# A change to a kernel

A Trainium2 kernel in raw Bass. Each change is traced through the code before it is run; then its result is given, and at the end why.

## The inputs

From the reference program:

~~~python
D_MODEL = 1024
BATCH = 1
SEQ = 256
DEPTH = 2
CHUNK = 64
Q_BLOCK = 128
N_MIXERS = 2
ATTN_HEADS = 8
ATTN_HEAD_DIM = D_MODEL // (2 * ATTN_HEADS)
ALIBI_MAX_BIAS = 8.0
MLSTM_INNER = 2 * D_MODEL
MLSTM_HEADS = 4
MLSTM_HEAD_DIM = MLSTM_INNER // MLSTM_HEADS
MLSTM_CONV = 4
QKV_BLOCK = 4
FFN_DENSE = ((8 * D_MODEL // 3 + 127) // 128) * 128
N_EXPERTS = 8
TOP_K = 2
FFN_EXPERT = 7 * D_MODEL // 2
N_ATTN_LAYERS = (DEPTH + 1) // 2
N_MLSTM_LAYERS = DEPTH // 2
NORM_EPS = 1e-6
kernel_name = 'hybrid_diffattn_mlstm_moe_trunk'
_drawn_inputs = setup_inputs
def setup_inputs(seed: int = 0) -> dict:
    key = jax.random.key(seed)
    ks = jax.random.split(key, 32)
    f32 = jnp.float32
    D, NA, NM = D_MODEL, N_ATTN_LAYERS, N_MLSTM_LAYERS
    DI, NH, DA = MLSTM_INNER, MLSTM_HEADS, ATTN_HEAD_DIM
    G = DI // QKV_BLOCK
    def nrm(k, shape, scale):
        return jax.random.normal(k, shape, f32) * scale
    b_gate = jnp.concatenate([nrm(ks[19], (NM, NH), 0.1),
                              jnp.linspace(3.0, 6.0, NH, dtype=f32)[None, :] + nrm(ks[20], (NM, NH), 0.1)], axis=-1)
    return {
        'x': nrm(ks[0], (BATCH, SEQ, D), 1.0),
        'c': nrm(ks[1], (BATCH, D), 1.0),
        'mod_w': nrm(ks[2], (DEPTH, D, 6 * D), D ** -0.5),
        'mod_b': nrm(ks[3], (DEPTH, 6 * D), 0.02),
        'norm_g': 1.0 + nrm(ks[4], (DEPTH, 4, D), 0.05),
        'attn_w_in': nrm(ks[5], (NA, D, 3 * D), D ** -0.5),
        'attn_w_out': nrm(ks[6], (NA, D, D), D ** -0.5),
        'attn_lambda': nrm(ks[7], (NA, 4, DA), 0.1),
        'attn_subln': 1.0 + nrm(ks[8], (NA, 2 * DA), 0.05),
        'ffn_w_gate': nrm(ks[9], (NA, D, FFN_DENSE), D ** -0.5),
        'ffn_w_up': nrm(ks[10], (NA, D, FFN_DENSE), D ** -0.5),
        'ffn_w_down': nrm(ks[11], (NA, FFN_DENSE, D), FFN_DENSE ** -0.5),
        'mlstm_w_in': nrm(ks[12], (NM, D, 2 * DI), D ** -0.5),
        'mlstm_conv_w': nrm(ks[13], (NM, MLSTM_CONV, DI), MLSTM_CONV ** -0.5),
        'mlstm_conv_b': nrm(ks[14], (NM, DI), 0.02),
        'mlstm_w_q': nrm(ks[15], (NM, G, QKV_BLOCK, QKV_BLOCK), QKV_BLOCK ** -0.5),
        'mlstm_w_k': nrm(ks[16], (NM, G, QKV_BLOCK, QKV_BLOCK), QKV_BLOCK ** -0.5),
        'mlstm_w_v': nrm(ks[17], (NM, G, QKV_BLOCK, QKV_BLOCK), QKV_BLOCK ** -0.5),
        'mlstm_w_gate': nrm(ks[18], (NM, 3 * DI, 2 * NH), (3 * DI) ** -0.5),
        'mlstm_b_gate': b_gate,
        'mlstm_skip': 1.0 + nrm(ks[21], (NM, DI), 0.05),
        'mlstm_norm': 1.0 + nrm(ks[22], (NM, DI), 0.05),
        'mlstm_w_out': nrm(ks[23], (NM, DI, D), DI ** -0.5),
        'moe_w_router': nrm(ks[24], (NM, D, N_EXPERTS), D ** -0.5),
        'moe_b_router': nrm(ks[25], (NM, N_EXPERTS), 0.01),
        'moe_w_gate': nrm(ks[26], (NM, N_EXPERTS, D, FFN_EXPERT), D ** -0.5),
        'moe_w_up': nrm(ks[27], (NM, N_EXPERTS, D, FFN_EXPERT), D ** -0.5),
        'moe_w_down': nrm(ks[28], (NM, N_EXPERTS, FFN_EXPERT, D), FFN_EXPERT ** -0.5),
    }
def setup_inputs(seed=0):
    import zlib
    import numpy as np
    out = dict(_drawn_inputs(seed))
    spreads = {}
    factors = {}
    for name, (base, spread) in spreads.items():
        noise = np.random.default_rng([zlib.crc32(name.encode()), seed]).standard_normal(out[name].shape)
        drawn = base * np.exp(spread * noise) if base else spread * noise
        out[name] = __import__('jax').numpy.asarray(drawn.astype(out[name].dtype))
    for name, factor in factors.items():
        out[name] = (out[name] * factor).astype(out[name].dtype)
    return out
~~~

## The kernel

This version passes the check below. Parts that the changes do not touch are left out, as marked.

~~~python
from collections import namedtuple
from contextlib import ExitStack
from functools import partial
import concourse.bass as bass
from concourse import mybir
ALU = mybir.AluOpType
ACT = mybir.ActivationFunctionType
F32 = mybir.dt.float32
I32 = mybir.dt.int32
U32 = mybir.dt.uint32
AX_X = mybir.AxisListType.X
P = 128
D = 1024
KT = D // P
S = 256
TT = S // P
HEADS, HD, DA = 8, 128, 64
FF = ((8 * D // 3 + 127) // 128) * 128
FT = FF // P
INNER = 2 * D
IT = INNER // P
MH, MD = 4, 512
MK = MD // P
CONV = 4
E = 8
FE = 7 * D // 2
ET = FE // P
CHUNK = 64
BDS = 3
EPS = 1e-6
LAMBDA_INIT = 0.2
BIG = 1e30
MOD_ENDS = (4, 12, 24)
MOD_PARTS = {0: (0, 4, 12), 1: (0, 12)}
EARLY = 4
SLOTS = 7
SLOT = 4096
WC = 512
PROBS = 3
TURNED = 4
DK = SLOT // D
DOWN_CHUNKS = [2, 2, 2, 4, 4, 4, 4]
PAIRS = FT // 2
KEPT = 4
UB = 4
MODS = {0: [[4], [5], [6, 7], [8, 9], [10, 11], []], 1: [[0, 1, 2], [3, 4, 5], [6, 7], [8, 9], [10, 11], []]}
def chunk_plan():
    up = lambda m, j, n=WC: (m, j * WC, n, "pe")
    mod = lambda layer, j: (f"mod{layer}", j * WC, WC, "dve")
    plan = [mod(0, j) for j in range(4)]
    for j in range(6):
        plan += [up("attn_in", j)] + [mod(0, m) for m in MODS[0][j]]
    plan += [("attn_out", k, DK, "pe") for k in range(0, KT, DK)]
    for j in range(6):
        n = min(WC, FF - j * WC)
        plan += [up("gate", j, n), up("up", j, n)] + [mod(1, m) for m in MODS[1][j]]
    k = 0
    for n in DOWN_CHUNKS:
        plan.append(("down", k, n, "pe"))
        k += n
    plan += [up("mlstm_in", j) for j in range(8)]
    plan += [("mlstm_out", k, DK, "pe") for k in range(0, IT, DK)]
    return plan
PLAN = chunk_plan()
NPRE = len(PLAN)
# ... lines 66 to 72 stand in the diff
FILLS["ffn"] = FILLS["attn"] + 12 + 2 * HEADS + 2 + KT // 2 + KT // 2
FILLS["down"] = FILLS["ffn"] + FT + 2
FILLS["x_m"] = FILLS["down"] + KT // 2
FILLS["cell"] = FILLS["x_m"] + IT // 2 + 3 * IT // 2
FILLS["moe"] = FILLS["cell"] + 6 * MH + 2 + KT // 2 + 2
AHEAD = 3
def fills_after_x(p):
    return FILLS["x_m"] + p + 1 + 3 * max(p - AHEAD, 0)
STAGES = {1: "ffn", 2: "x_m", 3: "moe"}
def fills_after_z(h):
    return FILLS["cell"] + (6 * h + 2 if h else 3)
EJ = FE // WC
FIRST = E - 1
RANKS = [0] + [(i + 1) // 2 if i % 2 else E - i // 2 for i in range(1, E)]
STEP = WC // P
WIDTHS = [P // 2] + list(range(P, S + 1, 16))
COARSE = [P // 2, P, P + P // 2, S]
HALF = P // 2
THIRD = RANKS.index(3)
GROUPS = [[RANKS.index(r) for r in places] for places in ([1, 3, 5, 7], [2, 4, 6])]
WIDE_WIDTHS = list(range(P, S + 1, 16))
CHAIN_WIDTHS = [204, 172]
QUARTER = P // 4
SLIM_FROM = [2, 1]
SLIM_PLACES = [places[first] for places, first in zip(GROUPS, SLIM_FROM)]
DC = 2 * WC
HK = KT // 2
ROUNDS = [(0, DC), (DC, DC), (2 * DC, DC), (3 * DC, WC)]
LAST = len(ROUNDS) - 1
ORDER = [[1, 3, 0, 0, 2, 2, 0, 0, 2, 2, 0, 3, 0, 1, 1, 0, 1, 3, 3], [1, 0, 0, 1, 0, 1, 0, 0, 1, 2, 0, 0, 2, 2, 2]]
BASE = HALF * 3
Unit = namedtuple("Unit", "member round part wide double first fill fills silu turn down downs")
Extra = namedtuple("Extra", "kind at half fill")
def chunk_parts(double, part="both"):
    halves = range(2) if double else range(1)
    return [(p, half) for p in ("gate", "up") if part in (p, "both") for half in halves]
def down_parts(u):
    if u.part == "gate":
        return []
    return [("down", 0), ("down", 1)] if u.double else [("down", 0)]
def chunk_place(part, half, first, double):
    n = DC if double else WC
    if part == "down":
        return None, None, first // WC + half
    return (slice(HK * half, HK * (half + 1)) if double else slice(0, KT)), slice(first, first + n), None
FIRST_PARTS = [(r, part, half) for r, (first, n) in enumerate(ROUNDS) for part, half in chunk_parts(n == DC)]
FIRST_PARTS += [(j, "down", 0) for j in range(EJ)]
FIRST_AT = {part: c for c, part in enumerate(FIRST_PARTS)}
def plan_groups():
    fill = silu = turn = down = 0
    plans, extras = [], []
    for g, places in enumerate(GROUPS):
        order = []
        for s, i in enumerate(ORDER[g]):
            seen = ORDER[g][:s].count(i)
            order.append((i, seen, "both") if i else (0, seen // 2, ("gate", "up", "both")[seen % 2 + seen // (2 * LAST) * 2]))
        assert [ORDER[g].count(i) for i in range(len(places))] == [2 * LAST + 1] + [len(ROUNDS)] * (len(places) - 1)
        assert order[0][0] and order[-1][0]
        n = len(order)
        wide_end = order.index((0, LAST, "both")) + 1
        later = {s: [] for s in range(n + 1)}
        later[wide_end + 1] += [("turn", st, half) for st in range(TT) for half in range(2)]
        for t in range(TT):
# ... lines 136 to 140 left out
        for s in range(n + 1):
            if s < n:
                i, r, part = order[s]
                wide, double = i == 0, r < LAST
                units.append(Unit(i, r, part, wide, double, r * DC, fill, STEP if wide else 2 if double else 1, silu, turn, down,
                                  0 if part == "gate" else STEP if wide else 1))
                fill += units[-1].fills
                silu += 0 if part == "up" else STEP if wide else 1
# ... lines 149 to 181 left out
def ring_place(c):
    return c - sum(x < c for x in ASIDE)
AnyCounts = namedtuple("AnyCounts", "full silu hidden down")
def any_counts():
    counts = [AnyCounts(0, 0, 0, 0)]
    for units in UNITS:
        for u in units:
            tiles = 2 * STEP if u.double else STEP
# ... lines 190 to 201 left out
def trunk(nc, a, out):
    with ExitStack() as ctx:
# ... lines 204 to 207 left out
        ring = sb("ring", [P, SLOTS, SLOT])
# ... lines 209 to 269 left out
        rank_at = sb("rank_at", [P, E])
        key_at = sb("key_at", [P, E])
        per_e = sb("per_e", [P, E, 6])
        arena = sb("arena", [P, 17712])
        at = [0]
        def area(n, first=None):
            if first is not None:
                at[0] = first
            at[0] += n
            assert at[0] <= 17712, at[0]
            return arena[:, at[0] - n:at[0]]
        xn = area(2048, 0).rearrange("p (t d) -> p t d", t=TT)
        gated = xn
        halves = [slice(0, D // 2), slice(D // 2, D)]
        mod_acc = area(1024).rearrange("p (b n) -> p b n", b=2)
        squared = [flat_h[:, D:D + 512], flat_h[:, D + 512:2 * D], mod_acc[:, 0], mod_acc[:, 1]]
        mod_rows = area(P)
        after_acc = at[0]
        rows = area(3 * P, after_acc).rearrange("p (r n) -> p r n", r=3)
        qT = area(2048, after_acc + 3 * P).rearrange("p (k s) -> p k s", k=KT)
        kT = area(2048).rearrange("p (k s) -> p k s", k=KT)
        v_nat = area(2048).rearrange("p (t d) -> p t d", t=TT)
        o_nat = area(2048).rearrange("p (t d) -> p t d", t=TT)
        probs_at = at[0]
        probs = area(PROBS * 2 * 384).rearrange("p (b c n) -> p b c n", b=PROBS, c=2)
        aT = area(2 * 384).rearrange("p (b n) -> p b n", b=2)
        oT = area(2048).rearrange("p (k s) -> p k s", k=KT)
        dist = area(384)
        lam_in = area(4 * DA).rearrange("p (i n) -> p i n", i=4)
        table_rows = o_nat[:, 0, :]
        block_rows = o_nat[:, 1, 0:512]
        router_rows = oT.rearrange("p k s -> p (k s)")[:, 0:D]
        hid = area(FT * S, after_acc).rearrange("p (k s) -> p k s", k=FT)
        row_sums_at = at[0]
        row_sums = area(4 * PAIRS * P).rearrange("p (i s n) -> p i s n", s=4, n=P)
        col_sums = area(2 * 3 * 512).rearrange("p (b s n) -> p b s n", b=2, n=512)
        early_rows = arena[:, row_sums_at:row_sums_at + 6 * 512].rearrange("p (b s n) -> p b s n", b=2, n=512)
        fold = area(4 * 3 * IT * 2 * MH, probs_at).rearrange("p (o k n) -> p o k n", o=4, n=2 * MH)
        spreads = area(4 * P).rearrange("p (o g i) -> p o g i", o=4, i=4)
        PAD = CONV - 1
        xm = area(IT * (S + PAD), 0).rearrange("p (k s) -> p k s", k=IT)
        xc = area(IT * S).rearrange("p (k s) -> p k s", k=IT)
        k_in = area(IT * S).rearrange("p (k s) -> p k s", k=IT)
        v_in = area(TT * INNER).rearrange("p (t d) -> p t d", t=TT)
        m_share = at[0]
        bd = area(BDS * 3 * P, m_share).rearrange("p (b m o) -> p b m o", b=BDS, m=3)
        dw = area(2 * 384, m_share).rearrange("p (b n) -> p b n", b=2)
        gates_T = area(S, m_share)
        xg = area(KT * S, 2048).rearrange("p (k s) -> p k s", k=KT)
        eh = area(ET * S).rearrange("p (k s) -> p k s", k=ET)
        ye = area(TT * D).rearrange("p (t d) -> p t d", t=TT)
        hx = ye
        last_gate = eh.rearrange("p k s -> p (k s)")[:, ET * S - D:ET * S]
        y_sum = area(TT * D).rearrange("p (t d) -> p t d", t=TT)
        scat_sel = area(2 * TT * S)
        logits_T = scat_sel[:, 0:S]
        scat = scat_sel[:, 0:TT * S].rearrange("p (t s) -> p t s", t=TT)
        sel = scat_sel[:, TT * S:2 * TT * S].rearrange("p (t s) -> p t s", t=TT)
        selw = area(TT * S).rearrange("p (t s) -> p t s", t=TT)
        pairs = area(2 * E * E).rearrange("p (b i e) -> p b i e", b=2, i=E)
        keys = area(E)
        ranks = area(E)
        placed = area(2 * E).rearrange("p (b e) -> p b e", b=2)
# ... lines 333 to 339 stand in the diff
        xq = area(KT * 448, 2048).rearrange("p (k s) -> p k s", k=KT)
        ehw = [area(STEP * S).rearrange("p (k s) -> p k s", k=STEP), scat_sel.rearrange("p (k s) -> p k s", k=STEP)]
        hn = area(2 * WC).rearrange("p (b n) -> p b n", b=2)
        ehn = area(2 * WC).rearrange("p (b n) -> p b n", b=2)
        ytw = area(KT * S)
        yn = area(3 * WC).rearrange("p (i n) -> p i n", i=3)
        scat_w = selw
        scat_n = area(3 * S).rearrange("p (i s) -> p i s", i=3)
        assert at[0] <= 13312
        xa = area(KT * 624, 2048).rearrange("p (k s) -> p k s", k=KT)
        ya = area(KT * 624).rearrange("p (k s) -> p k s", k=KT)
        tiles_of = lambda v: [v[:, i * S:(i + 1) * S] for i in range(v.shape[1] // S)]
        eha = [tiles_of(area(STEP * S)) + tiles_of(scat_sel), tiles_of(flat_t(yw[:, :, :]))]
        eha.append(tiles_of(scratch[:, TT * S:D]) + tiles_of(selw.rearrange("p t s -> p (t s)")) + tiles_of(area(S))
                   + tiles_of(arena[:, 16896:16896 + 3 * S]))
        assert at[0] <= 13312 and len(eha[2]) == 2 * STEP
        any_hid = lambda u: eha[2 if u.wide else u.turn % 2]
        any_flat = xa.rearrange("p k s -> p (k s)")
        any_yw = any_flat[:, 0:TT * D].rearrange("p (t d) -> p t d", t=TT)
        any_selw = any_flat[:, TT * D:TT * D + TT * S].rearrange("p (t s) -> p t s", t=TT)
        any_scat = any_flat[:, TT * D + TT * S:TT * D + 2 * TT * S].rearrange("p (t s) -> p t s", t=TT)
        sel_a = scratch[:, 0:TT * S].rearrange("p (t s) -> p t s", t=TT)
        last_gated = [scratch, arena[:, 2048:2048 + D]]
        selw_w = ytw[:, 0:TT * S].rearrange("p (t s) -> p t s", t=TT)
        selw_n = ytw[:, TT * S:TT * S + TT * 3 * P].rearrange("p (t i s) -> p t i s", t=TT, i=3)
        sel_g = scratch[:, 0:TT * 448].rearrange("p (t s) -> p t s", t=TT)
        ps = ctx.enter_context(nc.psum_tensor("ps", [P, 8, 512], F32))
        cA, cB, cC = 0, P, 2 * P
        conv_w = lambda j, t: vecs[:, cA + j * IT + t:cA + j * IT + t + 1]
        conv_b = lambda t: vecs[:, cA + 64 + t:cA + 65 + t]
        skip = lambda t: vecs[:, cA + 80 + t:cA + 81 + t]
        norm_m = lambda t: vecs[:, cA + 96 + t:cA + 97 + t]
        c_cols = vecs[:, cB:cB + KT]
        norm_g = lambda layer, i: vecs[:, cB + 8 + (layer * 4 + i) * KT:cB + 8 + (layer * 4 + i + 1) * KT]
        subln = vecs[:, cB + 72:cB + 73]
        mod_b = vecs[:, cC:cC + 96].rearrange("p (l n) -> p l n", l=2)
        consts = sem("consts")
        x_loaded = sem("x_loaded")
        rows_loaded = sem("rows_loaded")
        rows_clear = sem("rows_clear")
        lam_loaded = sem("lam_loaded")
        small_loaded = sem("small_loaded")
        landed = [sem(f"landed{s}") for s in range(SLOTS)]
        pe_read = sem("pe_read")
        freed = sem("freed")
        aside_landed = [sem(f"aside_landed{i}") for i in range(len(ASIDE))]
        u_full = sem("u_full")
        u_free = sem("u_free")
        dstep = sem("dstep")
        astep = sem("astep")
        pstep = sem("pstep")
        cond_ready = sem("cond_ready")
        scale_ready = sem("scale_ready")
        tables_loaded = sem("tables_loaded")
        tables_turned = sem("tables_turned")
        tables_ready = sem("tables_ready")
        acc_ready = sem("acc_ready")
        mod_summed = sem("mod_summed")
        mod_rows_ready = sem("mod_rows_ready")
        mod_turned = sem("mod_turned")
        first_low = sem("first_low")
        first_high = sem("first_high")
        x_new = sem("x_new")
# ... lines 403 to 520 left out
        def slot_up(s, n=WC):
            k = min(KT, SLOT // n)
# ... lines 523 to 558 left out
        def expert_chunk(sp, e, c):
# ... lines 560 to 565 left out
            ks, columns, _ = chunk_place(part, half, first, n == DC)
            src = up_rows(part, e, ks, columns)
            if c in ASIDE:
                parts = aside[ASIDE.index(c)]
                n = HK // len(parts)
                for i, dst in enumerate(parts):
                    sp.dma_start(dst, src[:, i * n:(i + 1) * n]).then_inc(aside_landed[ASIDE.index(c)], 16)
            else:
                sp.dma_start(slot_up(s, n), src).then_inc(landed[s], 16)
        def group_chunk(sp, e, u, part, half, c):
# ... lines 576 to 579 left out
            else:
                sp.dma_start(slot_up(s, DC if u.double else WC), up_rows(part, e, ks, columns)).then_inc(landed[s], 16)
        def sp_program(sp):
# ... lines 583 to 591 left out
            for c in [c for c in range(EC) if c not in ASIDE]:
                sp.wait_ge(freed, ring_place(c) + 1)
                expert_chunk(sp, FIRST, c)
                if ring_place(c) == SLOTS - 1:
                    for c in ASIDE:
# ... lines 597 to 609 left out
        def pool_program(pool):
# ... lines 611 to 616 left out
            pool.memset(cond[:, :, 0:31], 0.0)
            pool.memset(cond[:, :, 32:63], 0.0)
            pool.memset(exponent, -0.5)
            pool.memset(ones[:], 1.0)
            pool.memset(ident[:], 0.0)
            for i, r in enumerate(RANKS):
                pool.memset(rank_at[:, i:i + 1], float(r))
                pool.memset(key_at[:, i:i + 1], float(2 * E * S if i == FIRST else i))
            pool.memset(w_router[:], 0.0)
            pool.memset(ones_col[:, 0:31], 0.0)
            pool.memset(ones_col[:, 31:32], 1.0)
            pool.memset(ones_col[:, 32:63], 0.0)
            pool.memset(tri[:], 1.0)
            pool.memset(tri_strict[:], 1.0)
            pool.memset(causal[:], 0.0)
            link(pool.memset(block4[:], 1.0))
            pool.affine_select(out=ident[:], in_=ident[:], compare_op=ALU.not_equal, fill=1.0, base=0,
                               pattern=[[-1, P]], channel_multiplier=1)
            pool.affine_select(out=tri[:], in_=tri[:], compare_op=ALU.is_ge, fill=0.0, base=0,
                               pattern=[[1, P]], channel_multiplier=-1)
            pool.affine_select(out=tri_strict[:], in_=tri_strict[:], compare_op=ALU.is_gt, fill=0.0, base=0,
                               pattern=[[1, P]], channel_multiplier=-1)
            pool.affine_select(out=causal[:], in_=causal[:], compare_op=ALU.is_ge, fill=-BIG, base=0,
                               pattern=[[-1, P]], channel_multiplier=1)
            link(pool.affine_select(out=block4[:], in_=block4[:], compare_op=ALU.is_ge, fill=0.0, base=0,
                                    pattern=[[-4, P // 4]], channel_multiplier=1))
            pool.affine_select(out=block4[:], in_=block4[:], compare_op=ALU.is_ge, fill=0.0, base=3,
                               pattern=[[4, P // 4]], channel_multiplier=-1)
            pool.iota(slot_iota[:], pattern=[[1, S]], base=0, channel_multiplier=0,
                      allow_small_or_imprecise_dtypes=True)
            pool.iota(dist[:, 0:P], pattern=[[1, P]], base=0, channel_multiplier=-1,
                      allow_small_or_imprecise_dtypes=True)
            pool.iota(dist[:, P:3 * P], pattern=[[1, S]], base=-P, channel_multiplier=-1,
                      allow_small_or_imprecise_dtypes=True).then_inc(consts, 1)
            def power(src, dst, width):
                pool.wait_ge(var_ready, powers.next())
                pool.tensor_tensor(dst, src, exponent[:, 0:width], ALU.pow).then_inc(rstd_ready, 1)
            def tile_power(t):
                power(var[:, t:t + 1], rstd[:, t:t + 1], 1)
            def output_and_input_powers():
                for t in range(TT):
                    tile_power(t)
                    tile_power(t)
            for t in range(TT):
                tile_power(t)
            for heads in (slice(0, TURNED), slice(TURNED, HEADS)):
                pool.wait_ge(var_ready, powers.next())
                pool.tensor_tensor(rstd16[:, :, heads], var16[:, :, heads],
                                   exponent.rearrange("p (t h) -> p t h", t=TT)[:, :, heads], ALU.pow).then_inc(rstd_ready, 1)
            output_and_input_powers()
            output_and_input_powers()
            pool.wait_ge(u_free, FILLS["x_m"])
            pool.memset(xm[:, :, 0:PAD], 0.0).then_inc(consts, 1)
            pool.wait_ge(small_loaded, 16 * 2)
            for t in range(IT):
                if t >= BDS:
                    pool.wait_ge(bd_read, t - BDS + 1)
                pool.tensor_tensor(
                    bd[:, t % BDS].rearrange("p m (g o) -> p m g o", o=4),
                    qkv_blocks[:, :, t, :].unsqueeze(2).broadcast_to([P, 3, P // 4, 4]),
                    block4[:].unsqueeze(1).unsqueeze(3).broadcast_to([P, 3, P // 4, 4]),
                    ALU.mult).then_inc(bd_ready, 1)
            for h in range(MH):
                power(var, rstd, TT)
            output_and_input_powers()
            pool.memset(ye, 0.0)
            pool.wait_ge(logits_full, 1)
            pool.tensor_copy(gate_bc, last_gate).then_inc(hx_ready, 2)
            for t in range(TT):
                tile_power(t)
        def act_program(act):
            steps = Count()
            def link(ins):
                ins.then_inc(astep, 1)
                act.wait_ge(astep, steps.next())
            act.wait_ge(rows_clear, 1)
            cw = a["mlstm_conv_w"][0]
            act.dma_start(rows[8:72, 1, :], a["norm_g"].rearrange("l i (t p) -> (l i t) p", p=P)).then_inc(rows_loaded, 16)
            act.dma_start(rows[72:73, 1, :], a["attn_subln"]).then_inc(rows_loaded, 16)
            act.dma_start(rows[0:96, 2, :], a["mod_b"].rearrange("l (t p) -> (l t) p", p=P)).then_inc(rows_loaded, 16)
            act.dma_start(rows[0:64, 0, :], cw.rearrange("j (t p) -> (j t) p", p=P)).then_inc(rows_loaded, 16)
            act.dma_start(rows[64:80, 0, :], a["mlstm_conv_b"][0].rearrange("(t p) -> t p", p=P)).then_inc(rows_loaded, 16)
            act.dma_start(rows[80:96, 0, :], a["mlstm_skip"][0].rearrange("(t p) -> t p", p=P)).then_inc(rows_loaded, 16)
            act.dma_start(rows[96:112, 0, :], a["mlstm_norm"][0].rearrange("(t p) -> t p", p=P)).then_inc(rows_loaded, 16)
            def normed_x(t):
                act.wait_ge(rstd_ready, t + 1)
                act.activation(xn[:, t], x[:, t], ACT.Copy, scale=rstd[:, t:t + 1]).then_inc(xn_ready, 1)
            def square(src, i):
                act.activation(squared[i % 4], src, ACT.Square, accum_out=sq_sum[:, i:i + 1]).then_inc(sq_ready, 1)
            def down_square(t, c):
                i = 2 * t + c
                act.activation(yw[:, t, halves[c]], squared[i], ACT.Square, accum_out=sq_sum[:, i:i + 1]).then_inc(sq_ready, 1)
            def modulate(n, t, k):
                b = ps[:, (FILLS[STAGES[n]] - 2 * TT + 2 * t) % UB]
                return act.activation(hT[:, k, t * P:(t + 1) * P], b[:, k * P:(k + 1) * P], ACT.Identity,
                                      scale=mul_c[:, n, k:k + 1], bias=modc[:, n // 2, 24 * (n % 2) + k:24 * (n % 2) + k + 1])
            def output_to_input(n, powers):
                done = 2 * TT * (n - 1)
                fills = FILLS[STAGES[n]] - 2 * TT
                for t in range(TT):
                    for c in range(2):
                        if n == 3 and t == c == 1:
                            act.wait_ge(freed, SLOTS)
                        else:
                            act.wait_ge(y_full, done + 2 * t + c + 1)
                        if n == 2:
                            down_square(t, c)
                        else:
                            square(ps[:, 4 + 2 * t + c], 2 * t + c)
                    for c in range(2):
                        act.wait_ge(x_new, done + 2 * t + c + 1)
                        square(x[:, t, halves[c]], 2 * TT + 2 * t + c)
                    if t:
                        act.wait_ge(u_full, fills + 1)
                        for k in range(2):
                            modulate(n, 0, k)
                    act.wait_ge(rstd_ready, powers + 2 * t + 2)
                    act.activation(xn[:, t, halves[0]], x[:, t, halves[0]], ACT.Copy, scale=rstd[:, t:t + 1]).then_inc(xn_ready, 1)
                for k in range(2, 4):
                    ins = modulate(n, 0, k)
                ins.then_inc(u_free, 1)
                act.wait_ge(u_full, fills + 3)
                for k in range(4):
                    ins = modulate(n, 1, k)
                ins.then_inc(u_free, 1)
            act.wait_ge(consts, 1)
            act.wait_ge(u_free, 1)
            act.activation(cond[:, :, 31], c_cols, ACT.Silu).then_inc(cond_ready, 1)
            act.wait_ge(x_loaded, 16)
            for t in range(TT):
                act.activation(xn[:, t], x[:, t], ACT.Square, accum_out=sq_sum[:, t:t + 1]).then_inc(sq_ready, 1)
# ... lines 748 to 800 left out
                    move_aT(h - 1)
                if h >= 2:
                    move_o(h - 2)
            output_to_input(1, 4)
            u = FILLS["ffn"]
            for ft in range(FT):
                act.wait_ge(u_full, u + ft + 1)
                act.activation(hid[:, ft, :], ps[:, (u + ft) % UB, 0:S], ACT.Silu).then_inc(silu_ready, 1)
            output_to_input(2, 8)
            for p in range(IT // 2):
                act.wait_ge(conv_ready, p + 1)
                for t in range(2 * p, 2 * p + 2):
                    ins = act.activation(xc[:, t], xc[:, t], ACT.Silu, bias=conv_b(t))
                ins.then_inc(xc_ready, 1)
            act.wait_ge(logf_in, 1)
            link(act.activation(f_exp, f_abs, ACT.Exp, scale=-1.0))
            act.activation(f_exp, f_exp, ACT.Ln, bias=1.0).then_inc(logf_ln, 1)
            for h in range(MH):
                act.wait_ge(rmax_ready, h + 1)
                b = h % 2
                act.activation(e_m, m_sum, ACT.Exp, scale=-1.0)
                act.activation(dw[:, b, 0:P], dw[:, b, 0:P], ACT.Exp, bias=neg_m[:, 0:1])
                act.activation(dw[:, b, P:3 * P], dw[:, b, P:3 * P], ACT.Exp, bias=neg_m[:, 1:2]).then_inc(dw_ready, 1)
                act.wait_ge(u_free, fills_after_z(h))
                act.activation(z_in(h), z_in(h), ACT.Silu).then_inc(silu_ready, 1)
            output_to_input(3, 12 + MH)
            act.wait_ge(route, 1)
            act.activation(rt[:, :, 3, 1], rt[:, :, 3, 0], ACT.Exp).then_inc(route, 1)
            act.wait_ge(counts_ready, 1)
            act.wait_ge(hx_ready, 2)
            act.nop().then_inc(silu_moe, 2)
            act.nop().then_inc(turn_free, 2)
            def expert(e, width):
                tiles, sw = shape_of(width)
                def move_scat():
                    act.wait_ge(scat_full, e + 1)
                    act.activation(scat[:, 0:tiles, :],
                                   ps[:, 4, 0:tiles * S].rearrange("p (t s) -> p t s", t=tiles), ACT.Copy).then_inc(scat_ready, 1)
                if tiles == 2:
                    move_scat()
                if tiles == 1:
                    low = second_half(width)
                    for r in range(len(ROUNDS) + 1):
                        if r == 1:
                            move_scat()
                        if r < len(ROUNDS):
                            act.wait_ge(step_full, gates_done(r))
                            if r >= 2:
                                act.wait_ge(turn_full, round_count(r - 2))
                            ins = act.activation(hx[0:width, r % 2, 0:WC], ps[0:width, 0], ACT.Silu)
                            if r < LAST:
                                ins = act.activation(hx[0:width, r % 2, WC:DC], ps[low, 1], ACT.Silu)
                            ins.then_inc(silu_moe, 1)
                        if r:
                            m = r - 1
                            act.wait_ge(turn_full, round_count(m))
                            for b in range(ROUNDS[m][1] // WC):
                                first = (ROUNDS[m][0] + b * WC) // P
                                ins = act.activation(eh[:, first:first + STEP, 0:width],
                                                     ps[:, 6 + b].rearrange("p (c s) -> p c s", c=STEP)[:, :, 0:width], ACT.Copy)
                            ins.then_inc(turn_free, 1)
                else:
                    for ft in range(ET):
# ... lines 864 to 870 stand in the diff
                            gate = ps[:, i, 0:width]
                        act.activation(eh[:, ft, 0:width], gate, ACT.Silu).then_inc(silu_moe, 1)
                act.wait_ge(freed, SLOTS + FIRST_RING)
                for st in range(tiles):
                    for n in range(tiles):
                        r = second_half(sw[st]) if n else slice(0, sw[st])
                        src = ps[r, 4 + 2 * st + n]
                        ins = act.activation(ye[0:sw[st], st, n * 512:(n + 1) * 512], src, ACT.Copy)
                ins.then_inc(ye_ready, 1)
            def mean_square(t, c, y):
                act.activation(xn[:, t, halves[c]], y, ACT.Square, scale=float(D) ** -0.5,
                               accum_out=sq_sum[:, 2 * t + c:2 * t + c + 1]).then_inc(sq_ready, 1)
            def group(g, slim):
                units = UNITS[g]
                n = len(units)
                columns = lambda u: S if slim and u.member >= SLIM_FROM[g] else WC
                def hidden(u):
                    if u.wide:
                        if u.round:
                            last = [v for v in units if v.wide and v.downs and v.round == u.round - 1][0]
                            act.wait_ge(down_full, last.down + last.downs)
                        for b in range(STEP):
                            act.wait_ge(filled, u.fill + b + 1)
                            if u.double:
                                dst, src = ehw[b // 2][:, b % 2 * 2:b % 2 * 2 + 2], ps[:, (u.fill + b) % UB].rearrange("p (i s) -> p i s", i=2)
                            else:
                                dst, src = ehw[0][:, b], ps[:, (u.fill + b) % UB, 0:S]
                            act.activation(dst, src, ACT.Silu).then_inc(silued, 1)
                    else:
                        act.wait_ge(filled, u.fill + 1)
                        if u.turn >= 2:
                            act.wait_ge(turned, u.turn - 1)
                        r = slice(0, P if u.double else HALF)
                        act.activation(hn[r, u.turn % 2, 0:columns(u)], ps[r, u.fill % UB, 0:columns(u)], ACT.Silu).then_inc(silued, 1)
                def turned_hidden(u):
                    act.wait_ge(turned, u.turn + 1)
                    earlier = [v for v in units if not v.wide and v.turn == u.turn - 2]
                    for v in earlier:
                        act.wait_ge(down_full, v.down + v.downs)
                    size = columns(u) if u.double else columns(u) // 2
                    act.activation(ehn[:, u.turn % 2, 0:size], ps[:, 6 + u.turn % 2, 0:size], ACT.Copy).then_inc(copied, 1)
                def scatters():
                    act.wait_ge(group_turned, g + 1)
                    act.activation(scat_w, ps[:, 4].rearrange("p (t s) -> p t s", t=TT), ACT.Copy)
                    narrow = len(GROUPS[g]) - 1
                    act.activation(scat_n[:, 0:2], ps[:, 5].rearrange("p (i s) -> p i s", i=2), ACT.Copy)\
                        .then_inc(group_scat, 1 if narrow > 2 else 2)
                    if narrow > 2:
                        act.activation(scat_n[:, 2], ps[:, 6, 0:S], ACT.Copy).then_inc(group_scat, 1)
                for s in range(n + 1):
                    if s < n and not units[s].wide:
                        hidden(units[s])
                    if s == 0:
                        scatters()
                    elif not units[s - 1].wide:
                        turned_hidden(units[s - 1])
                    if s < n and units[s].wide and units[s].part != "up":
                        hidden(units[s])
                if g:
                    for t in range(TT):
                        act.wait_ge(group_spread, TT * g + t + 1)
                        mean_square(t, 0, ps[:, 2 * t])
                        act.wait_ge(half_gated, t + 1)
                        mean_square(t, 1, ps[:, 2 * t + 1])
            def any_group(g):
                units = UNITS[g]
                for s, u in enumerate(units):
# ... lines 938 to 941 left out
                    for ft in range(2 * STEP if u.double else STEP):
# ... lines 943 to 975 left out
        def gates_done(r, ft=None):
            if ft is None:
                return 2 + 2 * r + 1 if r < LAST else 2 + 2 * r + 2
            return 2 + 2 * DC // P * r + (ft // 2 * 2 + 2 if r < LAST else ft + 1)
        def ups_done(r, ft=None):
            if ft is None:
                return 2 + 2 * r + 2
            return gates_done(r, ft + (DC // P if r < LAST else 0))
# ... lines 984 to 987 left out
        def round_of(ft):
            return min(ft // (DC // P), LAST)
# ... lines 990 to 1047 left out
        def pe_program(pe):
# ... lines 1049 to 1492 left out
            def expert(e, width):
                tiles, sw = shape_of(width)
                taken = 0 if tiles == 1 else KT // 2
                def arrived(c):
                    if c in ASIDE:
                        i = ASIDE.index(c)
                        pe.wait_ge(aside_landed[i], 16 * len(aside[i]))
# ... lines 1500 to 1502 left out
                def up_weights(c, k):
                    if c in ASIDE:
                        parts = aside[ASIDE.index(c)]
# ... lines 1506 to 1513 left out
                def chunk_read(c):
                    owed[0] += c not in ASIDE
# ... lines 1516 to 1533 left out
                def double_half(r, part):
                    for half in range(2):
                        c = FIRST_AT[(r, part, half)]
                        arrived(c)
                        for i in range(HK):
# ... lines 1539 to 1545 left out
                            ins = pe.matmul(ps[low, b + 1], xg[:, k, 0:width], w[:, WC:DC], start=(k == 0), stop=(k == KT - 1))
                        chunk_read(c)
                    ins.then_inc(step_full, 1)
                def single():
# ... lines 1550 to 1558 left out
                    ins.then_inc(step_full, 2)
                def turn(r):
# ... lines 1561 to 1563 left out
                    for b in range(ROUNDS[r][1] // WC):
                        for c in range(STEP):
# ... lines 1566 to 1570 left out
                def double_tiles(r, part):
                    for half in range(2):
                        c = FIRST_AT[(r, part, half)]
                        arrived(c)
                        for ft in range(DC // P):
                            b = ft // 2
                            if half == ft % 2 == 0:
                                if r == 0 and part == "gate":
                                    pe.wait_ge(xg_ready, taken + b + 1)
                                if part == "up":
                                    pe.wait_ge(silu_moe, tile_count(DC // P * r + ft + 1))
                                elif r:
                                    pe.wait_ge(hx_ready, tile_count(DC // P * (r - 1) + ft + 1))
                            first = ft // STEP * WC + paired(ft % STEP).start
# ... lines 1585 to 1593 left out
                            if half and ft % 2:
                                ins.then_inc(step_full, 2)
                        chunk_read(c)
                def single_tiles():
# ... lines 1598 to 1600 left out
                    for ft in range(STEP):
                        pe.wait_ge(hx_ready, tile_count(DC // P * (LAST - 1) + 2 * ft + 1))
# ... lines 1603 to 1608 left out
                        ins.then_inc(step_full, 1)
                    for c in cs:
                        chunk_read(c)
                def down(j):
# ... lines 1613 to 1619 left out
                    for st in range(tiles):
                        for k in range(DK):
                            ft = DK * j + k
                            for n in range(2):
                                r = second_half(sw[st]) if n else slice(0, sw[st])
                                ins = pe.matmul(ps[r, 4 + 2 * st + n], eh[:, ft, st * P:st * P + sw[st]],
# ... lines 1626 to 1661 left out
                for t in range(TT):
                    for n in range(2):
                        for st in range(tiles):
                            ins = pe.matmul(ps[:, 4 + 2 * t + n], scat[0:sw[st], st, t * P:(t + 1) * P],
                                            ye[0:sw[st], st, n * 512:(n + 1) * 512], start=(st == 0), stop=(st == tiles - 1))
# ... lines 1667 to 1670 left out
            pe.nop().then_inc(step_full, 2)
            pe.nop().then_inc(turn_full, 2)
            def group(g, w, slim):
# ... lines 1674 to 1679 left out
                def arrived(s, part, half=0):
# ... lines 1681 to 1684 left out
                    return slot_up(c % SLOTS, DC if units[s].double else WC)
# ... lines 1686 to 1711 left out
                def wide_step(s, part):
# ... lines 1713 to 1715 left out
                    for ft in range(STEP):
# ... lines 1717 to 1726 left out
                def wide_half(s):
                    u = units[s]
                    for half in range(2):
                        weights_in = arrived(s, u.part, half)
                        for ft in range(DC // P):
# ... lines 1732 to 1734 left out
                            first = ft // STEP * WC + paired(ft % STEP).start
# ... lines 1736 to 1745 left out
                def double_step(s, part):
# ... lines 1747 to 1751 left out
                    for half in range(2):
                        weights_in = arrived(s, part, half)
                        for i in range(HK):
# ... lines 1755 to 1758 left out
                            rows, columns = P // strips, DC // strips
# ... lines 1760 to 1788 left out
                def turn(s):
# ... lines 1790 to 1797 left out
                    for c in range(STEP // 2 if is_slim(u) else STEP):
# ... lines 1799 to 1803 left out
                def wide_down(s):
# ... lines 1805 to 1809 left out
                    for part, chunk_half in parts:
                        wd = arrived(s, part, chunk_half)
                        for b in range(KT // 2):
                            if b == 2 and u.turn and chunk_half == 0:
                                pe.wait_ge(copied, u.turn)
                            for half in range(2):
                                dt = 2 * b + half
                                for k in range(STEP):
                                    f = STEP * chunk_half + k
                                    ins = pe.matmul(ps[:, 4 + b, half * S:half * S + w], wd[:, k, dt * P:(dt + 1) * P],
                                                    ehw[chunk_half][:, k, 0:w], start=(f == half == 0),
                                                    stop=(half == 1 and f == STEP * len(parts) - 1))
# ... lines 1822 to 1826 left out
                def narrow_down(s):
# ... lines 1828 to 1831 left out
                    tiles_each = STEP // 2 if is_slim(u) else STEP
# ... lines 1833 to 1836 left out
                    for part, half in parts:
                        wd = arrived(s, part, half)
                        for k in range(STEP):
                            f = STEP * half + k
                            first = f % tiles_each * turned_rows + f // tiles_each * rows
                            for q in range(strips):
                                ins = pe.matmul(ps[rows * q:rows * (q + 1), 4 + u.turn % 2, 0:columns], ehn[:, u.turn % 2, first:first + rows],
                                                wd[:, k, q * columns:(q + 1) * columns], start=(f == 0),
                                                stop=(f == STEP * len(parts) - 1))
# ... lines 1846 to 1984 left out
            def any_group(g):
# ... lines 1986 to 1990 left out
                def arrived(s, part, half=0):
# ... lines 1992 to 1995 left out
                    return slot_up(c % SLOTS, DC if units[s].double else WC)
# ... lines 1997 to 2010 left out
                def step(s):
# ... lines 2012 to 2014 left out
                    for ft in range(STEP):
# ... lines 2016 to 2023 left out
                def double_step(s, part):
                    i = units[s].member
                    w = CAPS[g][i]
                    for half in range(2):
                        ws = arrived(s, part, half)
                        for ft in range(2 * STEP):
                            if units[s].part == "both" and part == "up" and half == ft % 2 == 0:
                                pe.wait_ge(any_silu, ANY[base + s].silu + ft + 2)
                            first = ft // STEP * WC + paired(ft % STEP).start
# ... lines 2033 to 2042 left out
                def down(s):
# ... lines 2044 to 2047 left out
                    for part, chunk_half in parts:
                        wd = arrived(s, part, chunk_half)
                        for b in range(UB):
                            if chunk_half == 0 and ANY[base + s].down > ANY[base].down:
                                pe.wait_ge(any_added, ANY[base + s].down - UB + b + 1)
                            for half in range(2):
                                dt = 2 * b + half
                                for k in range(STEP):
                                    f = STEP * chunk_half + k
                                    ins = pe.matmul(ps[:, 4 + b, half * S:half * S + w], wd[:, k, dt * P:(dt + 1) * P],
                                                    any_hid(u)[f][:, 0:w], start=(f == half == 0),
                                                    stop=(half == 1 and f == STEP * len(parts) - 1))
# ... lines 2060 to 2120 left out
        def dve_program(dve):
# ... lines 2122 to 2657 left out
            def group(g, slim):
# ... lines 2659 to 2662 left out
                def products(u):
                    if u.part == "gate":
                        for b in range(STEP):
                            dve.wait_ge(silued, u.silu + b + 1)
                            dve.nop().then_inc(mulled, 1)
                    elif u.part == "up":
                        for b in range(STEP):
# ... lines 2670 to 2673 left out
                    elif u.wide:
                        for ft in range(STEP):
# ... lines 2676 to 2741 left out
            def any_group(g):
# ... lines 2743 to 2772 left out
                def products(s):
                    u = units[s]
                    gate_silu = ANY[base + gate_of(g, s)].silu
                    ups_before = ANY[base + s].full + (2 * STEP if u.double and u.part == "both" else 0)
                    for ft in range(2 * STEP if u.double else STEP):
# ... lines 2778 to 2813 left out
            def expert(e, width):
# ... lines 2815 to 2817 left out
                if tiles == 1:
                    low = second_half(width)
                    for r in range(len(ROUNDS)):
                        dve.wait_ge(silu_moe, round_count(r))
                        dve.wait_ge(step_full, ups_done(r))
                        h = hx[0:width, r % 2]
                        if r < LAST:
                            dve.tensor_tensor(h[:, 0:WC], h[:, 0:WC], ps[0:width, 2], ALU.mult)
                            ins = dve.tensor_tensor(h[:, WC:DC], h[:, WC:DC], ps[low, 3], ALU.mult)
# ... lines 2827 to 2829 left out
                else:
                    for ft in range(ET):
# ... lines 2832 to 2834 left out
                        dve.wait_ge(step_full, ups_done(r, i))
                        up = ps[:, i // 2, i % 2 * S:i % 2 * S + width] if r < LAST else ps[:, i, S:S + width]
                        dve.tensor_tensor(eh[:, ft, 0:width], eh[:, ft, 0:width], up, ALU.mult).then_inc(hx_ready, 1)
                dve.wait_ge(scat_full, e + 1)
                select_group(0)
                if tiles == 1:
                    gathered(0, KT - 2)
                    dve.wait_ge(freed, SLOTS + FIRST_RING)
                    dve.tensor_copy(ye[0:width, 0, 512:1024], ps[second_half(width), 5]).then_inc(half_ready, 1)
# ... lines 2844 to 2868 left out
        step_full = sem("step_full")
# ... lines 2870 to 2907 left out
~~~

## The check

Each version is built for the chip and then run in the instruction-level simulator with its race detector on. The run must end, and the outputs must be finite and agree with the reference within bounds. A version can fail by a data race, a semaphore race, a deadlock, NaN or inf, wrong values, a read of memory that it has not written, or a refusal by the build. The simulator fills memory that was never written with NaN and refuses most reads of bytes that still belong to an earlier tile.

## Change 1, to the kernel above

~~~diff
--- before.py
+++ after.py
@@ -66,7 +66,7 @@
 EC = 3 * FE // WC
 assert NPRE % SLOTS == 0 and EC % SLOTS == 0
 PRE_USES = NPRE // SLOTS
-ASIDE = (3, 8)
+ASIDE = (1, 3, 8)
 FIRST_RING = EC - len(ASIDE)
 FILLS = {}
 FILLS["attn"] = 1 + KT // 2
@@ -333,7 +333,8 @@
         yw = sb("yw", [P, TT, D])
         four = lambda v: v.rearrange("p (k n) -> p k n", n=DC)
         flat_t = lambda v: v.rearrange("p t d -> p (t d)")
-        aside = [[four(eh.rearrange("p k s -> p (k s)")[:, 2 * STEP * S:2 * STEP * S + SLOT])],
+        aside = [[four(eh.rearrange("p k s -> p (k s)")[:, 0:2 * STEP * S]), four(flat_t(ye))],
+                 [four(eh.rearrange("p k s -> p (k s)")[:, 2 * STEP * S:2 * STEP * S + SLOT])],
                  [four(flat_t(yw[:, :, :])), four(flat_t(y_sum))]]
         bn6 = sb("bn6", [P, TT, 6])
         picked = sb("picked", [P, 2, 4, 6])
@@ -864,7 +865,7 @@
                         r = round_of(ft)
                         i = ft - ROUNDS[r][0] // P
                         if r < LAST:
-                            act.wait_ge(step_full, gates_done(r, i))
+                            act.wait_ge(step_full, gates_done(r, i if r else DC // P - 1))
                             gate = ps[:, i // 2, i % 2 * S:i % 2 * S + width]
                         else:
                             act.wait_ge(step_full, ups_done(r, i))
~~~

### Trace

1. The diff by hunk.
   - Hunk 1: `ASIDE` goes from `(3, 8)` to `(1, 3, 8)`. `FIRST_RING`, `ring_place` and the `aside_landed` semaphores follow from it.
   - Hunk 2: a new first entry of `aside` places chunk 1 in `eh` columns 0:2048 and in all of `ye`.
   - Hunk 3: in the two-tile ACT path, round 0 waits for `gates_done(0, 7)` at every tile.

2. Shapes. `2 * STEP * S` = 2·4·256 = 2048, and `ye` is TT·D = 2048. `four` gives each [P, 2, 1024]. `HK // len(parts)` = 4 // 2 = 2, so the two DMAs carry `src[:, 0:2]` and `src[:, 2:4]`. PE waits for 16·2 = 32. The list order matches `ASIDE.index`: 1→0, 3→1, 8→2. No new SBUF is allocated.

3. Ring numbers. EC = 3·3584/512 = 21, so FIRST_RING goes from 19 to 18. Chunks 0..3 are gate/0, gate/1, up/0, up/1 of round 0. Ring places are now c=0→0, 2→1, 4→2, 5→3, 6→4, 7→5, 9→6, 10→7 and 20→17. The aside loads are therefore issued after chunk 9, whose wait is `freed` ≥ 7. Could PE starve on chunk 1? Those seven frees belong to the preloaded plan and need no expert chunk. Chunk 10 waits for 8, which counts chunk 0's read, and SP issues chunk 1's load before that wait. That order holds no cycle.

4. Does ACT overwrite chunk 1's weights in `eh` while PE reads them? Tile ft=0 writes `eh` 0:256. `gates_done(0, 7)` = 2 + (7 // 2·2 + 2) = 10. PE starts from 2 and adds 2 at half 1, ft 1, 3, 5, 7, so 10 means that the last matmul over chunk 1 is done. The `up` matmuls wait for `silu_moe` only after all gate matmuls, so PE reaches 10 without help from ACT. Rounds 1 and 2 keep `i`; the middle case r=1, i=0 gives 2+8+2 = 12, later still. Closed by the third hunk.

5. In the one-tile path, `hx` is `ye`. ACT writes `hx[0:width, 0, 0:WC]` after `step_full` ≥ `gates_done(0)` = 3. `double_half` increments once, after both halves, so chunk 1 has been read. Its `eh` writes come later, after `turn_full`. These also close.

6. Who used the bytes earlier? `eh` starts at 4096, so its new part is arena 4096:6144. That lies over the end of `xm` (0:4144) and part of `xc` (4144:8240), mLSTM operands. `ye` is 4096+7168 = 11264 to 13312, over the tail of `k_in` (8240:12336) and the start of `v_in` (12336:16432). The release at `freed` ≥ 7 comes after the mLSTM output chunks have been read. The detailed last uses of `xc` are left out; no printed line shows a later one.

7. Who else writes `ye` before PE reads it? Pool has:
   `output_and_input_powers()`
   `pool.memset(ye, 0.0)`
   `pool.wait_ge(logits_full, 1)`
   `pool.tensor_copy(gate_bc, last_gate).then_inc(hx_ready, 2)`.
   This memset was harmless while the aside buffers were the middle of `eh`, `yw` and `y_sum`. Now `ye` holds half of chunk 1.

8. What orders this memset against the DMA? SP's printed gate is `sp.wait_ge(freed, ring_place(c) + 1)`, value 7. On Pool, the preceding four powers wait on `var_ready` of stage 3. Their inputs include ACT's squares, and in `output_to_input(3, ...)` ACT waits for `freed` ≥ SLOTS = 7 before the last output square. So the last Pool powers, and the memset after them, come after the very event that releases SP. From that event SP is issuing the loads of chunks 9, 1, 3 and 8 while ACT, DVE and Pool are still normalising.

9. Could Pool wait for the load, or SP for the memset? Pool's printed program has no wait on any `aside_landed`. The first increment that covers the memset is `hx_ready` +2, after `logits_full`; SP's printed lines do not wait for it. Lines 597 to 609 and 560 to 565 are left out; the printed text shows no further gate there, and the old destinations needed none against this memset. The Trainium skill says that engines run their own streams and synchronise only through semaphores, and that DMA and engine ports are separate, so nothing in hardware orders the two writes.

10. If the memset lands second, k rows 2 and 3 of gate half 1 become zeros and the hidden values are wrong; if it lands first, the data survives. In both cases Pool and the DMA write the same bytes of `ye` without an order.

11. Weighing. Shapes, ring order and ACT's reuse of `eh` close. The fault is two unordered writes to arena 11264:13312, present on every schedule from the printed waits, and wrong values could only follow it. The forecast is that the race detector reports the memset of `ye` against chunk 1's load; the remaining doubt is an unseen SP wait.

Verdict before the run: it fails with a data race (chance of passing: 8 in 100).

### Result

The version failed with a data race.

~~~text
RaceCondition: Single-core race (core 0)
WRITE(arena) without proper synchronization with prior op WRITE(arena) that updates aside_landed0 to 32, but this WRITE only waited on aside_landed0 >= 0. The prior op is SDMA packets on HWDGE queue of SP (qSPDynamicHW) engines 0,1,2,3,4,5,6,7,8,9,10,11,12,13,14,15 (#73 on engine 0).
Prior Instruction I-189 :  SP DMACopy out=[dt.float32@arena_set+11264:[[17712, 128], [1024, 2], [1, 1024]]] in=[dt.float32@in_moe_w_gate_set+28442624:[[3584, 128], [458752, 2], [1, 1024]]] queue=qSPDynamicHW mode=Copy oob_is_err=True cce_op=AluOpType.bypass single_packet=False ant_dge_precooked=True  update:S[aside_landed0]+=16
Current Instruction I-1061 :  PL Memset out=[dt.float32@arena_set+11264:[[17712, 128], [1, 2048]]] mode=Const constant=0 
~~~

## Trying a fix

Steps 7 to 10 found it: current I-1061 is Pool's `pool.memset(ye, 0.0)`, prior I-189 chunk 1's load into arena 11264, and Pool's `aside_landed0` >= 0 is no wait. The load fills all of `ye`, so its zeros cannot serve; dropping the memset removes the unordered write.

~~~diff
--- before.py
+++ after.py
@@ -681,5 +681,4 @@
                 power(var, rstd, TT)
             output_and_input_powers()
-            pool.memset(ye, 0.0)
             pool.wait_ge(logits_full, 1)
             pool.tensor_copy(gate_bc, last_gate).then_inc(hx_ready, 2)
~~~

With the memset gone, the DMA is the only printed write of `ye` before the first expert. Both DMAs cover every partition, so rows beyond `width` hold finite weights instead of zeros. The memset carried no increment; `hx_ready` keeps its +2 from the `gate_bc` copy. Remaining risks are an unseen reader that needs exact zeros, and a hidden last use of the mLSTM bytes. Both look unlikely. Chance of passing: 80 in 100.

The patched version passed the check.

The run shows that nothing it executes needs the zeros and that the check meets no second fault. Lines that may read `hx` or `ye` are partly left out, so for a path that the run does not take, the need for zeros stays open. The patched version was not run on a chip. The patch cures the fault: the unordered write is gone, and the prefetch of chunk 1 into `eh` and `ye` keeps its overlap. It gives up only those zeros. The printed Pool lines hold no other memset of an aside buffer, and the patched run reported no further place.

## Why change 1 failed

Engines synchronise only through semaphores, as the Trainium skill's architecture overview states, so Pool's fill and SP's load into the same bytes need one between them. Before the change no aside buffer lay in `ye`, and ACT's use of `hx` came after `hx_ready`.

A chip would be harmed when the memset lands second: the on-chip copy of row blocks k = 6 and 7 (rows 768 to 1023), columns 0 to 1023, of `moe_w_gate` for expert 7 becomes zeros (not run).

The trace in hindsight. The forecast was right. Steps 7 to 9 decided it. Step 4 is false in "r=1, i=0 gives 2+8+2 = 12": `2 * DC // P * r` is 16, so the value is 20: the initial 2, eight counts each from round 0's gate and up matmuls, and 2 more. Its conclusion stands.

Step 8 assumed the chain through `var_ready`, whose increments are left out. Step 9 left an unseen SP wait open, and the message settles it, since the pair is unordered. Step 6 left the last reads of `xc` open; the patched version keeps that placement and ran without a report.

To carry over. When a prefetch destination moves into a shared buffer, list every read and write of those bytes by every engine and DMA, initialising memsets included, and find the chain of waits that orders each one against the load.
